# A change to a kernel

A Trainium2 kernel in raw Bass. Each change is traced through the code before it is run; then its result is given, and at the end why.

## The inputs

From the reference program:

~~~python
D_MODEL = 1024
BATCH = 1
SEQ = 256
DEPTH = 2
PLE_DIM = 256
N_EVEN = (DEPTH + 1) // 2
N_ODD = DEPTH // 2
DA_HEADS = 4
DA_HEAD_DIM = 64
DA_V_DIM = 2 * DA_HEAD_DIM
DA_QK_WIDTH = DA_HEADS * 2 * DA_HEAD_DIM
DA_WIDTH = DA_HEADS * DA_V_DIM
HG_HEADS = 4
HG_KDIM = 128
HG_VDIM = 128
HG_KWIDTH = HG_HEADS * HG_KDIM
HG_WIDTH = HG_HEADS * HG_VDIM
HG_CHUNK = 64
DL_HEADS = 16
DL_HEAD_DIM = D_MODEL // DL_HEADS
DL_PAIRS = ((128, 1), (512, 4), (2048, 16))
FFN_DIM = 4 * D_MODEL
ROPE_THETA = 500000.0
ROT_DIM = 64 // 4
ALPHA = (2 * DEPTH) ** 0.25
BETA = (8 * DEPTH) ** -0.25
LN_EPS = 1e-5
Q_BLOCK = 128
GRID_W = 64
CTX_LEN = 256
HEAD_DIM = 64
GLA_HEADS = 4
NA_HEADS = 6
SWA_HEADS = 6
SWA_KV_HEADS = 2
GLA_W = GLA_HEADS * HEAD_DIM
NA_W = NA_HEADS * HEAD_DIM
SWA_W = SWA_HEADS * HEAD_DIM
SWA_KV_W = SWA_KV_HEADS * HEAD_DIM
MIX_WIDTH = GLA_W + NA_W + SWA_W
GLA_RANK = 16
GLA_TAU = 16.0
GLA_CHUNK = 64
NA_KH = 8
NA_KW = 16
NA_QW = 16
NA_CB = NA_KW + NA_QW
def setup_inputs(seed=0):
    out = dict(first_inputs(seed))
    for name, value in second_inputs(seed + 1).items():
        if name != "x":
            out[name + "_2"] = value
    return out
def setup_inputs(seed=0):
    import zlib
    import numpy as np
    out = dict(_drawn_inputs(seed))
    spreads = {}
    factors = {'da_lambda': 8.0,
     'da_subln_g': 8.0,
     'hg_lb_logits': 8.0,
     'hg_norm_g': 8.0,
     'ple_norm_g': 4.135,
     'norm_mix_2': 4.272,
     'norm_ffn_2': 3.006,
     'gla_wa2_f_2': 2.898,
     'gla_norm_2': 8.0,
     'na_rpb_2': 8.0,
     'swa_sink_2': 8.0}
    for name, (base, spread) in spreads.items():
        noise = np.random.default_rng([zlib.crc32(name.encode()), seed]).standard_normal(out[name].shape)
        drawn = base * np.exp(spread * noise) if base else spread * noise
        out[name] = jnp.asarray(drawn.astype(out[name].dtype))
    for name, factor in factors.items():
        out[name] = (out[name] * factor).astype(out[name].dtype)
    return out
~~~

## The kernel

This version passes the check below. Parts that the changes do not touch are left out, as marked.

~~~python
import math
from contextlib import ExitStack
import numpy as np
import concourse.bass as bass
from concourse import mybir
from concourse.alu_op_type import AluOpType as ALU
F32 = mybir.dt.float32
F32R = mybir.dt.float32r
U32 = mybir.dt.uint32
ACT = mybir.ActivationFunctionType
AX = mybir.AxisListType
P = 128
D = 1024
DC = D // P
# ... lines 15 to 18 left out
DEPTH = 2
# ... lines 20 to 27 left out
GRID_W = 64
# ... lines 29 to 32 left out
HD = 64
QSCALE = HD ** -0.5
NEG = -1e30
RPB_R, RPB_C = 15, 2 * GRID_W - 1
# ... lines 37 to 43 stand in the diff
    out["ident"] = np.eye(P)
    out["meanD"] = np.full((P, P), 1.0 / D)
    out["mean128"] = np.full((P, P), 1.0 / P)
    out["mean64"] = (p[:, None] // HD == p[None, :] // HD) / HD
    def rotation(half):
        r = np.zeros((P, P))
        for m in range(P):
            base, d = m // HD * HD, m % HD
            if d < half:
                r[base + d + half, m] = -1.0
            elif d < 2 * half:
                r[base + d - half, m] = 1.0
# ... lines 56 to 58 left out
    d = p % HD
# ... lines 60 to 65 left out
    row, col = (t // GRID_W).astype(np.float32), (t % GRID_W).astype(np.float32)
    ang2 = np.concatenate([row[:, None] * inv2, col[:, None] * inv2], -1).astype(np.float32)
# ... lines 68 to 90 left out
class Queue:
    def __init__(self, nc, eng, sem):
        self.nc, self.eng, self.sem, self.n, self.seen = nc, eng, sem, 0, {}
    def wait(self, *tokens):
        for t in tokens:
            if t is None:
                continue
            sem, val, key = t
            if self.seen.get(key, 0) < val:
                self.eng.wait_ge(sem, val)
                self.seen[key] = val
    def done(self, ins):
        ins.then_inc(self.sem, 1)
        self.n += 1
        return (self.sem, self.n, id(self))
    def now(self):
        return (self.sem, self.n, id(self)) if self.n else None
class Program:
    def __init__(self, nc, ctx, io):
# ... lines 110 to 126 left out
        self.high = sb(ctx, "high", SPLIT, TB * P, dt=F32R)
        self.low = sb(ctx, "low", SPLIT, TB * P, dt=F32R)
        self.X = sb(ctx, "X", DC, T2)
        self.XH = sb(ctx, "XH", DC, T2, dt=F32R)
        self.XL = sb(ctx, "XL", DC, T2, dt=F32R)
# ... lines 132 to 136 left out
        self.mod = sb(ctx, "mod", 2, 48, 2)
# ... lines 138 to 143 left out
        self.bank = [ctx.enter_context(nc.psum_tensor(f"bank{i}", [P, 512], F32)) for i in range(8)]
        self.read = [None] * 8
        self.turn = {"gemm": 0, "score": 0, "turned": 0, "out": 0}
        self.first = {"gemm": 0, "score": 2, "turned": 4, "out": 6}
        self.blocks = []
        self.tile_seen, self.split, self.freed = -1, 0, 0
        self.sq_read, self.rs_read, self.pt_read, self.T_read = [None] * 2, [None] * 2, [None] * 2, [None] * 3
        self.tmp_read, self.xh_read = [None] * 4, None
# ... lines 152 to 154 left out
        self.fillers = []
# ... lines 156 to 158 left out
    def load_consts(self, ctx, names, s, waits=()):
        self.pool.wait(*waits)
        for name in names:
            self.c[name] = self.sb(ctx, f"c{s}_{name}", CONST[name].shape[1])
            self.nc.gpsimd.dma_start(self.c[name][:, :], self.io[name]).then_inc(self.s_start[s], 16)
            self.n_loads[s] += 16
        self.const_waits = (self.s_start[s], self.n_loads[s])
    def need_consts(self):
        if self.const_waits is not None:
# ... lines 168 to 175 stand in the diff
                self.fillers.pop(0)
    def finish(self, filler):
        while filler in self.fillers:
            self.fill(0.01)
    def scratch(self, n):
        w = n // SEQ
        self.turn_tmp = (self.turn_tmp + w - 1) // w * w
        parts = [(self.turn_tmp + j) % 4 for j in range(w)]
        self.turn_tmp += w
        def read(token):
            for part in parts:
                self.tmp_read[part] = token
        return self.TMP[:, parts[0] * SEQ:parts[0] * SEQ + n], [self.tmp_read[part] for part in parts], read
    def col(self, name, i=0, n=1):
        o, w = PARAMS[name]
        return self.par[:, o + i:o + i + n]
    def take(self, pool):
        b = self.first[pool] + self.turn[pool] % 2
        self.turn[pool] += 1
        self.pe.wait(self.read[b])
        self.read[b] = None
        return b
    def fence(self):
        queues = [self.pe, self.act, self.dve, self.pool]
        marks = [q.now() for q in queues]
        for q in queues:
            q.wait(*marks)
    def split_tile(self, t):
        nc, r, o = self.nc, t % RING, t % SPLIT
        raw, high, low = self.ring[:, r, :], self.high[:, o, :], self.low[:, o, :]
        nc.scalar.wait_ge(self.s_tile[r], 16 * (t // RING + 1))
        if t >= SPLIT:
            nc.scalar.wait_ge(self.s_free, t - SPLIT + 1)
        nc.scalar.copy(high, raw).then_inc(self.s_high, 1)
        nc.vector.wait_ge(self.s_high, t + 1)
        nc.vector.tensor_tensor(low, raw, high.bitcast(F32), ALU.subtract).then_inc(self.s_low, 1)
    def weights(self, requests):
        at = len(self.blocks)
# ... lines 214 to 224 stand in the diff
        return self.high[:, tile % SPLIT, s], self.low[:, tile % SPLIT, s]
    def matmul(self, *a, hold=False, **kw):
        mm = self.nc.tensor.matmul(*a, **kw)
        done = len(self.blocks) // TB if not hold else (len(self.blocks) - 1) // TB
        if self.freed < done:
            mm.then_inc(self.s_free, 1)
            self.freed += 1
        return mm
    def last_matmul(self, *a, **kw):
        return self.pe.done(self.nc.tensor.matmul(*a, **kw))
    def product(self, out, name, layer, col, ks, moving):
        return self.products([out], [(name, layer, col)], ks, moving)[0]
    def products(self, outs, columns, ks, moving):
        n, tokens = len(ks), []
        for i, c in enumerate(ks):
            for out, (name, layer, col) in zip(outs, columns):
                wh, wl = self.weights([(name, layer, c, col)])
                xh, xl = moving(c)
                self.matmul(out, wh, xh, hold=True, start=(i == 0), stop=False)
                self.matmul(out, wh, xl, hold=True, start=False, stop=False)
                if i < n - 1:
                    self.matmul(out, wl, xh, start=False, stop=False)
                else:
                    tokens.append(self.last_matmul(out, wl, xh, start=False, stop=True))
        return tokens
# ... lines 250 to 262 left out
def on(q, waits, fn, *a, **kw):
    q.wait(*waits)
    return q.done(fn(*a, **kw))
SEQS = slice(CTX, T2)
# ... lines 267 to 273 left out
        k.fillers = [first, context_norm(k), second]
# ... lines 275 to 293 left out
def split(k, src, waits, high, low):
    nc = k.nc
    th = on(k.act, [*waits, k.xh_read], nc.scalar.copy, high, src)
    return on(k.dve, [*waits, th], nc.vector.tensor_tensor, low, src, high.bitcast(F32), ALU.subtract)
def split_x(k, i, waits):
    return split(k, k.X[:, i, SEQS], waits, k.XH[:, i, SEQS], k.XL[:, i, SEQS])
def moving_x(k, toks, s=SEQS):
    def get(c):
        k.pe.wait(toks[c] if isinstance(toks, list) else toks)
        return k.XH[:, c, s], k.XL[:, c, s]
    return get
def rows_x(k, toks):
    def get(c, tile):
        k.pe.wait(toks[c] if isinstance(toks, list) else toks)
# ... lines 308 to 310 left out
class Mean:
    def __init__(self, k, n, stat, count=DC, square=True, pool="out"):
        self.k, self.n, self.stat, self.square, self.count = k, n, stat, square, count
        self.bank, self.added, self.summed, self.waiting = k.take(pool), 0, 0, None
        self.token = None
    def add(self, x, tok):
        k = self.k
        if self.square:
# ... lines 319 to 328 left out
            self.waiting = (x, tok, j)
        else:
            self.flush()
            self.waiting = (x, tok, None)
    def flush(self):
        k = self.k
        if self.waiting is None:
            return
        x, tok, j = self.waiting
        self.waiting = None
# ... lines 339 to 348 left out
def rsqrt_of(k, mean, eps_col, r=0):
# ... lines 350 to 352 left out
    k.read[b] = t = on(k.act, [t, k.rs_read[r]], nc.scalar.activation, rs, k.bank[b][:, 0:mean.n], ACT.Ln,
                       bias=k.c["cols"][:, eps_col:eps_col + 1])
    return on(k.act, [t], nc.scalar.activation, rs, rs, ACT.Exp, scale=-0.5)
def layer_norm(k, g, b, layer, mean):
    nc = k.nc
    bank, t = mean.end()
    k.fill(1)
    squares = Mean(k, SEQ, k.c["meanD"][:, :])
    for i in range(DC // 2):
        xs = k.X[:, 2 * i:2 * i + 2, SEQS]
        m = k.bank[bank][:, 0:SEQ].unsqueeze(1).to_broadcast([P, 2, SEQ])
        k.read[bank] = tc = on(k.dve, [t], nc.vector.tensor_tensor, xs, xs, m, ALU.subtract)
        squares.add(k.X[:, 2 * i, SEQS], tc)
        squares.add(k.X[:, 2 * i + 1, SEQS], tc)
    t = rsqrt_of(k, squares, 0)
    k.fill(5)
    out = []
    started = []
    def finish_chunk():
        i, x, bias, ts = started.pop(0)
        xh, xl = k.XH[:, i, SEQS], k.XL[:, i, SEQS]
        th = on(k.act, [ts, k.xh_read], nc.scalar.activation, xh, x, ACT.Identity, bias=bias)
        tl = on(k.dve, [th], nc.vector.scalar_tensor_tensor, xl, x, bias, xh.bitcast(F32), ALU.add, ALU.subtract)
        k.x_ready[i] = on(k.pool, [tl], nc.gpsimd.tensor_scalar, x, x, bias, None, ALU.add)
        out.append(tl)
    for i in range(DC):
        x = k.X[:, i, SEQS]
        ts = on(k.dve, [t], nc.vector.scalar_tensor_tensor, x, x, k.col(g, layer * DC + i), k.RS[:, 0, 0:SEQ],
                ALU.mult, ALU.mult)
        if len(started) == 2:
            finish_chunk()
        started.append((i, x, k.col(b, layer * DC + i), ts))
    while started:
# ... lines 386 to 392 stand in the diff
        means.append(Mean(k, math.prod(x.shape[1:]), stat, count=1))
# ... lines 394 to 400 stand in the diff
            rs = rs.rearrange("p (a t) -> p a t", t=SEQ)
        t = on(k.dve, [ready[i]], nc.vector.scalar_tensor_tensor, x, x, g(i), rs, ALU.mult, ALU.mult)
        k.rs_read[i] = t
        if gates is not None:
            t = on(k.dve, [t], nc.vector.tensor_tensor, x, x, gates[i], ALU.mult)
        out.append(split(k, x, [t], high[i], low[i]))
    return out
def rope(k, dst, rot, tok):
    nc = k.nc
    k.need_consts()
    b = k.take("gemm")
    k.pe.wait(tok)
    t = k.last_matmul(k.bank[b][:, 0:SEQ], rot[0], dst, start=True, stop=True)
    tmp, free, read = k.scratch(SEQ)
    t1 = on(k.dve, [t, *free], nc.vector.tensor_tensor, tmp, k.bank[b][:, 0:SEQ], rot[2], ALU.mult)
    k.read[b] = t1
    t2 = on(k.dve, [t], nc.vector.tensor_tensor, dst, dst, rot[1], ALU.mult)
    t = on(k.dve, [t1, t2], nc.vector.tensor_tensor, dst, dst, tmp, ALU.add)
    read(t)
    return t
def turn(k, blocks, PTi, toks, copy_on):
# ... lines 422 to 424 left out
    for pair in sorted({kt // 2 for kt, _, _ in blocks}):
        b = k.take("turned")
        mine = [x for x in blocks if x[0] // 2 == pair]
        for kt, qt, src in mine:
            o = (kt % 2) * SEQ + qt * P
            t_turned = k.pe.done(nc.tensor.transpose(k.bank[b][:, o:o + P], src, k.c["ident"][:, :]))
        have = {kt: min(q for a, q, _ in mine if a == kt) * P for kt, _, _ in mine}
# ... lines 432 to 436 left out
            t = on(q, [t_turned, k.pt_read[PTi]], copy, k.PT[:, PTi, kt * SEQ + q0:kt * SEQ + q0 + n],
                   k.bank[b][:, at:at + n])
# ... lines 439 to 445 stand in the diff
            scores_of(k, units[step], step)
        if 1 <= step <= n:
# ... lines 448 to 454 stand in the diff
            values_of(k, units[step - 2])
def scores_of(k, u, i):
# ... lines 457 to 460 left out
    if u["prepare"] is not None:
        k.pe.wait(*(u["prepare"]() or []))
    u["done"] = []
    for bank_cols, parts in u["scores"]:
        b = k.take("score")
        for (o, n, q, kk) in parts:
            t = k.last_matmul(k.bank[b][:, o:o + n], q, kk, start=(o == 0), stop=True, skip_group_check=True)
        u["done"].append((b, t))
def exponentials(k, u):
# ... lines 470 to 472 left out
    if u.get("nb") is not None:
        k.dve.wait(k.nb_ready[u["nb"]])
    rows, j = [], 0
    for (bank_cols, parts), (b, t) in zip(u["scores"], u["done"]):
        for (o, n, _, _), (To, bias, start, sink) in zip(parts, bank_cols):
            t_max = on(k.dve, [t], nc.vector.tensor_tensor_reduce, T[:, To:To + n], k.bank[b][:, o:o + n], bias, -1.0,
                       start, ALU.add, ALU.min, u["nm"][:, j:j + 1])
            rows.append((To, n, j, t_max))
            j += 1
        k.read[b] = t_max
    if u.get("nb") is not None:
        k.nb_read[u["nb"]] = t_max
    for To, n, j, t_max in rows:
        u["exp"] = on(k.act, [t_max], nc.scalar.activation, T[:, To:To + n], T[:, To:To + n], ACT.Exp,
                      bias=u["nm"][:, j:j + 1], scale=-1.0, accum_out=u["den"][:, j:j + 1])
    u["sink"] = sink
    if sink is not None:
        u["exp"] = on(k.act, [t_max], nc.scalar.activation, u["es"][:, 0:j + 1], u["nm"][:, 0:j + 1], ACT.Exp, bias=sink)
# ... lines 491 to 534 left out
        k.read[k.obank] = u["tok"][-1]
BIGNUM = 3.0e38
# ... lines 537 to 546 left out
def projections(k, name, layer, plan, toks, early=False):
    nc = k.nc
    rotate = None
    for first, *entry in plan:
# ... lines 551 to 555 left out
        n, done = s.stop - s.start, 0
        while done < len(dsts):
            group = range(done, min(done + (2 if early else 1), len(dsts)))
            early, done = False, group.stop
            banks = [k.take("gemm") for _ in group]
# ... lines 561 to 580 left out
    toks = k.x_toks
    for layer in range(DEPTH):
# ... lines 583 to 586 left out
        toks = layer_norm(k, "ln1_g", "ln1_b", layer, mean)
# ... lines 588 to 595 left out
def ffn1(k, layer, toks):
    nc = k.nc
    half = FFN // P // 2
    with ExitStack() as scope:
        hh, hl = (k.sb(scope, f"hidden_{n}{layer}", half, SEQ, dt=F32R) for n in ("high", "low"))
        hid_read = None
        for part in range(2):
            th = []
            products = []
            for i in range(half):
                if not products:
                    group = [i, i + 1] if (part, i) == (0, 0) else [i]
                    banks = [k.take("gemm") for _ in group]
                    products = list(zip(banks, k.products([k.bank[b][:, 0:SEQ] for b in banks],
# ... lines 610 to 627 left out
        k.xh_read = hid_read
# ... lines 629 to 638 left out
        k.read[b] = k.x_ready[i] = t
# ... lines 640 to 643 left out
    ph, pl = (k.sb(scope, f"p_{n}{layer}", PLE // P, SEQ, dt=F32R) for n in ("high", "low"))
# ... lines 645 to 662 left out
        k.read[b] = t = on(k.act, [t], nc.scalar.copy, e[:, i, :], k.bank[b][:, 0:SEQ])
# ... lines 664 to 669 left out
def add_embedding(k, scope, layer, e, toks):
    nc = k.nc
    gate = k.sb(scope, f"gate{layer}", DC, SEQ)
    gates = []
# ... lines 674 to 677 left out
        k.read[b] = t = on(k.act, [t], nc.scalar.activation, g, k.bank[b][:, 0:SEQ], ACT.Sigmoid)
        t = on(k.dve, [t, k.rs_read[1]], nc.vector.tensor_tensor, g, g, e[:, i, :], ALU.mult)
        gates.append(on(k.dve, [t, k.x_ready[i]], nc.vector.tensor_tensor, g, g, k.X[:, i, SEQS], ALU.add))
    k.xh_read = k.pe.now()
# ... lines 682 to 696 left out
def even_mixer(k, toks, cs):
    nc = k.nc
    with ExitStack() as scope:
# ... lines 700 to 709 left out
        for _ in projections(k, "ev_w_in", 0, [(0, chunks(qT), SEQS, QSCALE, ACT.Copy, rot, whole),
                                               (4, chunks(kT), SEQS, 1.0, ACT.Copy, rot, whole),
                                               (None, [8, 9, 10, 11], V, 0, range(2, 4))], toks, early=True):
# ... lines 713 to 716 left out
        rest = projections(k, "ev_w_in", 0, [(12, chunks(hq), SEQS, 1.0, ACT.Copy, None, None),
# ... lines 718 to 720 left out
        k.fillers.insert(0, rest)
        lp = k.col("lam", 0, 256)
        t0 = on(k.dve, [], nc.vector.tensor_tensor_reduce, lp[:, 0:64], lp[:, 0:64], lp[:, 64:128], 1.0, 0.0, ALU.mult,
                ALU.add, c[:, 0:1])
        t1 = on(k.dve, [], nc.vector.tensor_tensor_reduce, lp[:, 128:192], lp[:, 128:192], lp[:, 192:256], 1.0, 0.0,
                ALU.mult, ALU.add, c[:, 1:2])
# ... lines 727 to 729 left out
        t = on(k.dve, [t], nc.vector.tensor_scalar, k.neglam, k.neglam, -LAM_INIT, None, ALU.add)
        t_g = on(k.dve, [], nc.vector.tensor_scalar, g, k.col("sub_g"), 1.0 - LAM_INIT, None, ALU.mult)
        k.dve.wait(t_g)
        k.pe.wait(k.dve.now(), k.act.now())
        with ExitStack() as inner:
# ... lines 735 to 737 left out
            units, done = [], []
            for h in range(HEADS_E):
                sc = []
                for comp in range(2):
                    r = slice(HD * comp, HD * comp + HD)
                    parts = [(qt * SEQ, (qt + 1) * P, qT[r, h, qt * P:(qt + 1) * P], kT[r, h, 0:(qt + 1) * P])
                             for qt in range(NQ)]
                    bank_cols = [(comp * 512 + qt * SEQ, causal[:, qt, 0:(qt + 1) * P], BIGNUM, None)
                                 for qt in range(NQ)]
                    sc.append((bank_cols, parts))
# ... lines 748 to 754 stand in the diff
            lb, oml = k.small[:, 56:60], k.small[:, 60:64]
            t = on(k.dve, [], nc.vector.tensor_tensor, lb, k.col("lb", 0, 4), k.col("lb", 4, 4), ALU.subtract)
            on(k.act, [], nc.scalar.activation, flat(hq), flat(hq), ACT.Silu)
            on(k.act, [], nc.scalar.activation, flat(hg), flat(hg), ACT.Silu)
            t = on(k.act, [t], nc.scalar.activation, lb, lb, ACT.Sigmoid)
# ... lines 760 to 765 stand in the diff
                              [done[1], done[3]], [k.XH[:, s, SEQS] for s in pairs], [k.XL[:, s, SEQS] for s in pairs])
            scope_end(k)
        with ExitStack() as inner:
# ... lines 769 to 771 left out
        residual(k, "ev_w_out", 0, moving_x(k, [t for t in mixed for _ in range(2)]), range(DC), ALPHA, mean)
        k.xh_read = k.pe.now()
# ... lines 774 to 778 left out
def value_rows(k, name, layer, chunks, V, off, tiles, toks):
# ... lines 780 to 782 left out
    banks = [k.take(["gemm", "out"][i // 2]) for i in range(len(tiles))]
    t = k.rows_product([k.bank[b][:, 0:n] for b in banks], name, layer, chunks, DC,
                       lambda c, i: stationary(c, tiles[i]))
    for i, b in enumerate(banks):
        k.read[b] = on(k.act, [t], nc.scalar.copy, V[:, i, off:off + n], k.bank[b][:, 0:n])
    k.value_tok = k.read[banks[-1]]
def hgrn2(k, scope, q, f, g, V, lb, oml):
# ... lines 790 to 792 left out
    S = k.sb(scope, "hgrn_state", HEADS_E, 3, P)
    flat = lambda x: x[:, :, :].rearrange("p h t -> p (h t)")
    halves, out = [], []
    for half in range(2):
        s = slice(half * W // 2, (half + 1) * W // 2)
# ... lines 798 to 805 stand in the diff
    return out
def hgrn_decays(k, half, part, q, f, lb, oml):
    nc = k.nc
    v1, a1 = nc.vector, nc.scalar
    W = HEADS_E * SEQ // 2
    lf, kk, b, qi, ki, qo, ks, _ = part
    ch = lambda x: x.rearrange("p (c t) -> p c t", t=CH)
    for i in range(2):
        h, s = 2 * half + i, slice(i * SEQ, (i + 1) * SEQ)
        t = on(k.dve, [], v1.tensor_scalar, lf[:, s], f[:, s], oml[:, h:h + 1], lb[:, h:h + 1], ALU.mult, ALU.add)
    t = on(k.dve, [t], v1.tensor_scalar, kk, lf, -1.0, 1.0, ALU.mult, ALU.add)
    t = on(k.act, [t], a1.activation, lf, lf, ACT.Ln)
    yield
    t = on(k.dve, [t], v1.tensor_tensor_scan, b, k.keep[:, :], lf, 0.0, ALU.mult, ALU.add)
    mid = ch(b)[:, :, CH // 2 - 1:CH // 2].to_broadcast([P, W // CH, CH])
    end = ch(b)[:, :, CH - 1:CH].to_broadcast([P, W // CH, CH])
# ... lines 822 to 827 left out
    yield
# ... lines 829 to 835 left out
    yield
def hgrn_heads(k, half, part, S, V, g, ahead):
# ... lines 838 to 843 left out
    k.pe.wait(k.dve.now())
# ... lines 845 to 857 left out
    k.read[b0] = ta
# ... lines 859 to 865 left out
    k.read[bt] = tk = on(k.act, [t], a1.copy, turned, k.bank[bt][:, :])
# ... lines 867 to 869 left out
    for c in range(n_chunks - 1):
# ... lines 871 to 876 left out
        for h in range(2):
            add, state = k.bank[bs][:, h * P:(h + 1) * P], S[:, 2 * half + h, :, :]
            if c == 0:
                ts = on(k.dve, [t], v1.tensor_copy, state[:, c, :], add)
            else:
                ts = on(k.dve, [t, k.dve.now()], v1.scalar_tensor_tensor, state[:, c, :], state[:, c - 1, :],
                        dc[:, h * n_chunks + c:h * n_chunks + c + 1], add, ALU.mult, ALU.add)
        k.read[bs] = ts
    next(ahead, None)
    k.fill(3)
    k.pe.wait(ta, ts)
    oT = hd(kk)
    bo = k.take("turned")
# ... lines 890 to 898 left out
    k.read[bo] = t = on(k.act, [t], a1.copy, kk, k.bank[bo][:, :])
    next(ahead, None)
    s, mixed = slice(2 * half, 2 * half + 2), slice(4 + 2 * half, 6 + 2 * half)
    return rms_heads(k, [oT], k.c["mean128"][:, :], lambda i: k.col("hg_g"), [g[:, s, :]], 0, [t],
                     [k.XH[:, mixed, SEQS]], [k.XL[:, mixed, SEQS]])
def odd_mixer(k, toks):
    nc = k.nc
    with ExitStack() as scope:
        qT, kT = k.sb(scope, "odd_q", DC, SEQ), k.sb(scope, "odd_k", DC, SEQ)
        V = k.sb(scope, "odd_v", NQ, D)
        mh, ml = (k.sb(scope, f"odd_mixed_{n}", DC, SEQ, dt=F32R) for n in ("high", "low"))
# ... lines 910 to 913 left out
        for _ in projections(k, "od_w_in", 0, [(None, [2 * DC + 4 * half + i for i in range(4)], V, 512 * half, range(2, 4))
                                               for half in range(2)], toks):
            pass
        t_values = k.value_tok
        heads = [projections(k, "od_w_in", 0, [(c, [qT[:, c, :]], SEQS, QSCALE, ACT.Copy, rot, whole),
# ... lines 919 to 927 stand in the diff
            r, c = head_rows(h), h // 2
# ... lines 929 to 941 stand in the diff
        mean = Mean(k, SEQ, k.c["meanD"][:, :], square=False)
        residual(k, "od_w_out", 0, moving, range(DC), ALPHA, mean)
        k.xh_read = k.pe.now()
        scope_end(k)
# ... lines 946 to 952 stand in the diff
        out = k.bank[b][:, 0:512]
        for c in range(DC):
            wh, wl = k.weights([("w_mod_2", layer, c, 4 * i + j) for j in range(4)])
            k.matmul(out, cs[:, c, :], wh, hold=True, start=(c == 0), stop=False)
            if c < DC - 1:
                k.matmul(out, cs[:, c, :], wl, start=False, stop=False)
# ... lines 959 to 976 stand in the diff
    ccv = cc.rearrange("p (c s) -> p c s", s=2)
    t = on(k.act, [], nc.scalar.activation, cc, cc, ACT.Silu)
# ... lines 979 to 981 left out
def context_norm(k):
    mean = Mean(k, CTX, k.c["meanD"][:, :], pool="score")
    for i in range(DC):
        mean.add(k.X[:, i, 0:CTX], None)
        yield 0.5
    t = rsqrt_of(k, mean, 1, 1)
    k.context_toks = modulate(k, 0, "norm_mix", 0, [0], 0, 1, t)
def modulate(k, layer, norm, section, sides, lo, r, t):
    nc = k.nc
    sh, sc = (k.mod[:, layer, section + o:section + o + DC, :] for o in (0, DC))
    gs = k.gs[:, :].rearrange("p (c s) -> p c s", s=2)
    g = k.col(norm, layer * DC, DC).unsqueeze(2).to_broadcast([P, DC, 2])
    tg = on(k.dve, [k.mod_ready], nc.vector.tensor_scalar, gs, sc, 1.0, None, ALU.add)
    tg = on(k.dve, [tg], nc.vector.tensor_tensor, gs, gs, g, ALU.mult)
    started, out = [], [None] * DC
    def finish_part():
        i, s, shift, tmp, ts, read = started.pop(0)
        xh, xl = k.XH[:, i, s], k.XL[:, i, s]
        th = on(k.act, [ts, k.xh_read], nc.scalar.activation, xh, tmp, ACT.Identity, bias=shift)
        out[i] = on(k.dve, [th], nc.vector.scalar_tensor_tensor, xl, tmp, shift, xh.bitcast(F32), ALU.add, ALU.subtract)
        read(out[i])
    for i in range(DC):
        for side in sides:
            s = slice(side * CTX, (side + 1) * CTX)
            tmp, free, read = k.scratch(CTX)
            ts = on(k.dve, [t, tg, *free], nc.vector.scalar_tensor_tensor, tmp, k.X[:, i, s], gs[:, i, side:side + 1],
# ... lines 1008 to 1010 left out
            started.append((i, s, sh[:, i, side:side + 1], tmp, ts, read))
# ... lines 1012 to 1019 left out
def gated_residual(k, name, layer, moving, ks, gate, lo, mean):
    nc = k.nc
    for i in range(DC):
        b = k.take("gemm")
        t = k.product(k.bank[b][:, 0:T2 - lo], name, layer, i, ks, moving)
        for side in range(lo // CTX, 2):
            s = slice(side * CTX, (side + 1) * CTX)
            t2 = on(k.dve, [t], nc.vector.scalar_tensor_tensor, k.X[:, i, s],
                    k.bank[b][:, side * CTX - lo:(side + 1) * CTX - lo], k.mod[:, layer, gate + i, side:side + 1],
                    k.X[:, i, s], ALU.mult, ALU.add)
        k.read[b] = t2
        if mean is not None:
            mean.add(k.X[:, i, lo:T2], t2)
def second_block(k, mean):
    nc = k.nc
    for layer in range(DEPTH):
# ... lines 1036 to 1039 left out
        k.xh_read = k.pe.now()
        toks = modulated_norm(k, layer, "norm_ffn", 24, lo, mean)
        mean = swiglu(k, layer, lo, toks)
    t = rsqrt_of(k, mean, 1)
    with ExitStack() as scope:
        y = k.sb(scope, "y", DC, SEQ)
        for i in range(DC):
            t2 = on(k.dve, [t], nc.vector.scalar_tensor_tensor, y[:, i, :], k.X[:, i, SEQS], k.col("final", i),
# ... lines 1048 to 1051 left out
def swiglu(k, layer, lo, toks):
    nc = k.nc
    n, half = T2 - lo, DFF // P // 2
    with ExitStack() as scope:
        hh, hl = (k.sb(scope, f"hidden2_{x}{layer}", half, n, dt=F32R) for x in ("high", "low"))
        hid_read = None
        for part in range(2):
# ... lines 1059 to 1076 stand in the diff
                read(t)
                th.append(t)
            def moving(c):
# ... lines 1080 to 1085 left out
            hid_read = k.pe.now()
        k.xh_read = hid_read
        scope_end(k)
    return mean
def token_mixers(k, layer, lo, mean):
    nc = k.nc
    if layer == 0:
        toks = modulated_norm(k, layer, "norm_mix", 0, CTX, mean)
        k.pe.wait(k.context_toks[-1])
    else:
        toks = modulated_norm(k, layer, "norm_mix", 0, 0, mean)
    with ExitStack() as scope:
        sb = lambda n, *shape: k.sb(scope, f"{n}{layer}", *shape)
        nq, nk, sq, sk = sb("nq", 3, T2), sb("nk", 3, T2), sb("sq", 3, T2), sb("sk", 1, T2)
        V = sb("v2", 4, 512)
        k.load_consts(scope, ["cos2", "sin2", "rot2", "window", "near"], 2 + layer, k.scope_marks)
        if layer > 0:
            k.pool.wait(k.pe.now())
        nc.gpsimd.dma_start(k.wa2[:, :], k.io["wa2"][layer]).then_inc(k.s_wa2, 16)
        rot = (k.c["rot2"][:, :], k.c["cos2"][:, :], k.c["sin2"][:, :])
        new, both = slice(lo, T2), slice(0, T2)
# ... lines 1107 to 1109 left out
        with ExitStack() as inner:
# ... lines 1111 to 1113 left out
            for _ in project((6, chunks(gg, 2, new), new, 1.0, ACT.Silu, None, None), early=True):
                pass
            nc.scalar.preload_act_table_set(LNEXP)
            for _ in project((8, chunks(z, 1, both), both, 1.0, ACT.Copy, None, None),
                             (0, chunks(gq, 2, new), new, QSCALE, ACT.Copy, None, None),
# ... lines 1119 to 1122 left out
            attentions = project((9, chunks(nq, 3, new), new, QSCALE, ACT.Copy, None, None),
                                 (12, chunks(nk, 3, both), both, 1.0, ACT.Copy, None, None),
                                 (18, chunks(sq, 3, new), new, QSCALE, ACT.Copy, rot, x_part),
                                 (21, chunks(sk, 1, both), both, 1.0, ACT.Copy, rot, x_part),
                                 (None, [15, 16, 17, 22], V, 0, range(4)))
            k.fillers.insert(0, attentions)
            k.act.wait(k.dve.now())
# ... lines 1130 to 1140 stand in the diff
        k.nb_read = [on(k.pool, [], nc.gpsimd.memset, k.NB[:, :, :], 0.0)] * 2
        k.nb_ready = [None] * 2
        k.SW = sb("swapped", T2)
        window, near = view(k.c["window"], 0, NQ, T2), view(k.c["near"], 0, NQ, SEQ)
# ... lines 1145 to 1152 stand in the diff
                for h in range(6):
                    c, r = h // 2, head_rows(h)
                    keys = CTX if side == 0 else T2
                    prepare, nb = None, None
                    if kind == 0:
                        q, kk, vo = nq, nk[:, c, :], h * HD
                        start, sink = BIGNUM, None
                        if side:
                            if 1 <= h < NA_H - 1:
                                prepare = lambda h=h: near_bias(k, layer, h + 1, near)
                            nb = h % 2
# ... lines 1164 to 1169 stand in the diff
                    if not side:
                        bias = [zeros, zeros]
                    sc = []
                    for qt in range(NQ):
                        qs = q[r, c, side * CTX + qt * P:side * CTX + (qt + 1) * P]
                        sc.append(([(qt * 512, bias[qt], start, sink)], [(0, keys, qs, kk[r, 0:keys])]))
                    at = (2 + 3 * kind + c, slice(side * CTX, (side + 1) * CTX))
                    units.append(dict(prepare=prepare, scores=sc, diff=False, first=h % 2 == 0, last=h % 2 == 1, at=r,
                                      nb=nb, v=lambda kt, vo=vo: V[:, kt, vo:vo + HD], tok=done,
                                      store=lambda bank, t, at=at: split(k, bank, [t], k.XH[:, at[0], at[1]],
                                                                         k.XL[:, at[0], at[1]])))
        attend(k, units)
# ... lines 1182 to 1195 stand in the diff
    nb = k.NB[:, h % 2, :].rearrange("p (a b) -> p a b", b=512)
    k.pool.wait(k.nb_read[h % 2])
    for row in range(SEQ // GRID_W):
        qt, r = row // 2, slice((row % 2) * GRID_W, (row % 2 + 1) * GRID_W)
        dst = nb[r, qt, CTX:T2].rearrange("p (a b) -> p a b", b=GRID_W)
        nc.gpsimd.dma_start(dst, k.io["rpb"][layer, h, 7 - row:7 - row + SEQ // GRID_W].rearrange("a c n -> c a n")).then_inc(s, 16)
    k.bias_count[h % 2] += 64
    nc.gpsimd.wait_ge(s, k.bias_count[h % 2])
    t = on(k.pool, [], nc.gpsimd.tensor_tensor, nb[:, :, CTX:T2], nb[:, :, CTX:T2], near, ALU.add)
    k.nb_ready[h % 2] = t
def gla(k, scope, layer, lo, q, kT, z, V, o):
    nc = k.nc
    n_chunks = T2 // CH
    buf = lambda name, *shape: k.sb(scope, f"gla{layer}_{name}", *shape)
    decay = [buf(name, T2)[:, :] for name in ("log_decay", "sum", "sum_from_end")]
    sets = [[buf(f"{name}{i}", T2)[:, :] for name in ("q", "k_in", "k_out")] + [k.small[:, 80 + 8 * i:88 + 8 * i]]
            for i in range(2)]
# ... lines 1213 to 1222 stand in the diff
            t_zero = on(k.pool, [k.pe.now()], nc.gpsimd.memset, AT, 0.0)
        o_tokens[pair] = gla_unit(k, lo, d, pair, V, o, sets[i % 2], keT, AT, S, tokens, t_zero, ahead, share,
                                  o_tokens[pair])
        free[i % 2] = k.pe.now()
        tokens = (list(ahead) or [None])[-1]
    return o_tokens
def gla_decays(k, layer, lo, d, pair, q, kT, z, decay, out, free, i):
# ... lines 1230 to 1236 left out
    bz = k.take("out")
    t = k.last_matmul(k.bank[bz][:, :], k.wa2[rows, pair * P:(pair + 1) * P], z[rows, 0, :], start=True, stop=True)
    k.read[bz] = t = on(k.act, [t, k.dve.now()], a1.activation, la, k.bank[bz][:, :], ACT.Identity,
                        bias=k.col("ba", (layer * 2 + d) * 2 + pair))
    t1 = on(k.dve, [t, k.act.now()], v1.scalar_tensor_tensor, b, la, -1.0, la, ALU.mult, ALU.min)
    t1 = on(k.act, [t1], a1.activation, b, b, ACT.Exp)
    t1 = on(k.act, [t1], a1.activation, b, b, ACT.Ln, bias=k.c["cols"][:, 2:3])
    yield None
    t = on(k.dve, [t1], v1.scalar_tensor_tensor, la, la, 0.0, b, ALU.min, ALU.subtract)
    t = on(k.dve, [t], v1.tensor_tensor_scan, b, k.keep[:, 0:T2], la, 0.0, ALU.mult, ALU.add)
    if d == 1:
        t = on(k.dve, [t], v1.tensor_tensor, la, la, b, ALU.subtract)
        t = on(k.dve, [t], v1.tensor_tensor, ch(b_end), ch(la), ch(b)[:, :, CH - 1:CH].to_broadcast([P, n_chunks, CH]),
               ALU.add)
        b = b_end
    edge = slice(CH - 1, CH) if d == 0 else slice(0, 1)
    td = on(k.dve, [t], v1.tensor_tensor, ch(la), ch(b), ch(b)[:, :, edge].to_broadcast([P, n_chunks, CH]), ALU.subtract)
# ... lines 1254 to 1256 left out
    yield None
# ... lines 1258 to 1262 left out
def gla_unit(k, lo, d, pair, V, o, inputs, keT, AT, S, tokens, t_zero, ahead, share, t_out):
# ... lines 1264 to 1273 left out
    k.read[bt] = tk = on(k.act, [t], a1.copy, keT, k.bank[bt][:, :].rearrange("p (a f) -> p a f", f=P))
# ... lines 1275 to 1289 left out
        k.read[b0] = ta
# ... lines 1291 to 1294 left out
    banks = [k.take("out"), k.take("out")]
# ... lines 1296 to 1301 left out
    for n, c in enumerate(order[:-1]):
        add = k.bank[banks[c % 2]][:, c // 2 * P:(c // 2 + 1) * P]
# ... lines 1304 to 1309 left out
    k.read[banks[0]] = k.read[banks[1]] = ts
# ... lines 1311 to 1327 left out
        k.read[bo] = on(k.act, [t], a1.copy, dst, k.bank[bo][:, lo:T2])
    else:
        k.read[bo] = on(k.dve, [t, t_out], v1.tensor_tensor, dst, dst, k.bank[bo][:, lo:T2], ALU.add)
# ... lines 1331 to 1334 left out
    k.tiles = tiles
# ... lines 1336 to 1353 left out
def kernel(**inputs):
# ... lines 1355 to 1367 left out
    toks = lambda a: _np.transpose(chunked(a), (2, 1, 0))
# ... lines 1369 to 1392 left out
    low = _np.zeros((DEPTH, D, P), _np.float32)
# ... lines 1394 to 1397 left out
    tiles = -(-n_blocks // (TB * RING)) * RING
# ... lines 1399 to 1403 left out
    for i, (name, layer, kc, col) in enumerate(k.blocks):
# ... lines 1405 to 1408 left out
def build(nc, io, tiles):
    ctx = ExitStack()
    with ctx:
# ... lines 1412 to 1414 left out
        for s in k.s_tile:
            nc.tensor.wait_ge(s, 16 * tiles // RING)
        nc.tensor.wait_ge(k.s_low, k.split)
    return k
~~~

## The check

Each version is built for the chip and then run in the instruction-level simulator with its race detector on. The run must end, and the outputs must be finite and agree with the reference within bounds. A version can fail by a data race, a semaphore race, a deadlock, NaN or inf, wrong values, a read of memory that it has not written, or a refusal by the build. The simulator fills memory that was never written with NaN and refuses most reads of bytes that still belong to an earlier tile.

## Change 1, to the kernel above

~~~diff
--- before.py
+++ after.py
@@ -37,7 +37,7 @@
 TB = 8
 RING = 5
 SPLIT = 4
-AHEAD = 2
+AHEAD = 3
 def consts():
     p = np.arange(P)
     out = {}
@@ -168,8 +168,8 @@
             for q in (self.pe, self.dve, self.pool):
                 q.eng.wait_ge(*self.const_waits)
             self.const_waits = None
-    def fill(self, us):
-        while self.fillers and us > 0:
+    def fill(self, us, of=None):
+        while self.fillers and us > 0 and (of is None or self.fillers[0] in of):
             try:
                 us -= next(self.fillers[0])
             except StopIteration:
@@ -214,11 +214,11 @@
         self.blocks += requests
         tile, o = at // TB, at % TB
         assert o + len(requests) <= TB
+        while self.split <= min(tile + AHEAD, self.tiles - 1) and self.freed >= self.split - SPLIT + 1:
+            self.split_tile(self.split)
+            self.split += 1
+        assert self.split > tile
         if tile > self.tile_seen:
-            while self.split <= min(tile + AHEAD, self.tiles - 1):
-                assert self.split < SPLIT or self.freed >= self.split - SPLIT + 1, (self.split, self.freed)
-                self.split_tile(self.split)
-                self.split += 1
             self.nc.tensor.wait_ge(self.s_low, tile + 1)
             self.tile_seen = tile
         s = slice(o * P, (o + len(requests)) * P)
@@ -386,7 +386,7 @@
         finish_chunk()
     k.rs_read[0] = ts
     return out
-def rms_heads(k, o, stat, g, gates, eps_col, toks, high, low):
+def rms_heads(k, o, stat, g, gates, eps_col, toks, high, low, between=None):
     nc = k.nc
     means, out = [], []
     for x, t in zip(o, toks):
@@ -394,7 +394,10 @@
         means[-1].add(x, t)
     means[-1].flush()
     ready = [rsqrt_of(k, m, eps_col, i) for i, m in enumerate(means)]
-    k.fill(4)
+    if between is None:
+        k.fill(4)
+    else:
+        between()
     for i, x in enumerate(o):
         rs = k.RS[:, i, 0:means[i].n]
         if len(x.shape) == 3:
@@ -439,7 +442,7 @@
         out.append(t)
         k.read[b] = t
     return out, t_turned
-def attend(k, units, fill=0.0):
+def attend(k, units, fill=0.0, of=None):
     n = len(units)
     for step in range(n + 2):
         if step < n:
@@ -448,7 +451,7 @@
             normalise(k, units[step - 1])
         if step < n:
             exponentials(k, units[step])
-        k.fill(fill)
+        k.fill(fill, of)
         if 1 <= step <= n:
             transposes_of(k, units[step - 1])
         if step >= 2:
@@ -748,7 +751,7 @@
                 units.append(dict(prepare=None, scores=sc, diff=True, first=True, last=True, at=slice(0, P),
                                   v=lambda kt, h=h: V[:, kt, h * P:(h + 1) * P], tok=done,
                                   store=lambda bank, t, h=h: on(k.act, [t], nc.scalar.copy, o[:, h, :], bank)))
-            attend(k, units, 7.0)
+            attend(k, units, 7.0, [rest])
             k.finish(rest)
             k.xh_read = k.pe.now()
             flat = lambda buf: buf[:, :, :].rearrange("p h t -> p (h t)")
@@ -760,6 +763,7 @@
             t_f = on(k.act, [], nc.scalar.activation, flat(hf), flat(hf), ACT.Sigmoid)
             t = on(k.dve, [t], nc.vector.tensor_scalar, oml, lb, -1.0, 1.0, ALU.mult, ALU.add)
             nc.scalar.preload_act_table_set(LNEXP)
+            k.fill(6)
             k.dve.wait(t, t_f)
             pairs = [slice(0, 2), slice(2, 4)]
             mixed = rms_heads(k, [o[:, s, :] for s in pairs], k.c["mean128"][:, :], lambda i: g, None, 0,
@@ -798,8 +802,8 @@
         part = [x[:, s] for x in full]
         decays = hgrn_decays(k, half, part, flat(q)[:, s], flat(f)[:, s], lb, oml)
         halves.append((part, decays))
-    list(halves[0][1])
-    k.fill(8)
+    for _ in halves[0][1]:
+        k.fill(3)
     for half, (part, _) in enumerate(halves):
         ahead = halves[1][1] if half == 0 else iter(())
         out += hgrn_heads(k, half, part, S, V, g, ahead)
@@ -919,9 +923,13 @@
                                                (DC + c, [kT[:, c, :]], SEQS, 1.0, ACT.Copy, rot, whole)], toks)
                  for c in range(DC)]
         k.fillers = heads + k.fillers
-        def prepare(c):
-            k.finish(heads[c])
-            return [k.dve.now()]
+        ready = {}
+        def prepare(h):
+            c = (h + 1) // 2
+            if c < DC and c not in ready:
+                k.finish(heads[c])
+                ready[c] = k.dve.now()
+            return [ready[h // 2]]
         mask = view(k.c["dilated"], 0, NQ, SEQ)
         units, done = [], []
         for h in range(HEADS_O):
@@ -929,13 +937,13 @@
             parts = [(qt * SEQ, (qt + 1) * P, qT[r, c, qt * P:(qt + 1) * P], kT[r, c, 0:(qt + 1) * P])
                      for qt in range(NQ)]
             bank_cols = [(qt * SEQ, mask[:, qt, 0:(qt + 1) * P], BIGNUM, None) for qt in range(NQ)]
-            units.append(dict(prepare=(lambda c=c: prepare(c)) if h % 2 == 0 else None, scores=[(bank_cols, parts)],
+            units.append(dict(prepare=lambda h=h: prepare(h), scores=[(bank_cols, parts)],
                               diff=False, first=h % 2 == 0, last=h % 2 == 1, at=r,
                               v=lambda kt, h=h: V[:, kt, h * HD:(h + 1) * HD], tok=done,
                               store=lambda bank, t, c=c: split(k, bank, [t], mh[:, c, :], ml[:, c, :])))
         k.pe.wait(t_values)
         k.xh_read = None
-        attend(k, units, 3.0)
+        attend(k, units, 3.0, heads)
         def moving(c):
             k.pe.wait(done[c])
             return mh[:, c, :], ml[:, c, :]
@@ -946,7 +954,18 @@
     return mean
 def modulations(k, layer, cs, row):
     nc = k.nc
-    row_read = [None, None]
+    row_read, waiting = [None, None], None
+    def turn_rows(i, t):
+        b = k.take("gemm")
+        k.pe.wait(t)
+        for j in range(4):
+            t = k.pe.done(nc.tensor.transpose(k.bank[b][:, 4 * j:4 * j + 4], row[0:4, i % 2, j * P:(j + 1) * P],
+                                              k.c["ident"][0:4, 0:4]))
+        row_read[i % 2] = t
+        bias = k.col("b_mod", 48 * layer + 4 * i, 4).unsqueeze(2).to_broadcast([P, 4, 2])
+        m, parts = k.mod[:, layer, 4 * i:4 * i + 4, :], k.bank[b][:, 0:16].rearrange("p (c s) -> p c s", s=4)
+        t = on(k.dve, [t], nc.vector.tensor_tensor, m, parts[:, :, 0:2], bias, ALU.add)
+        k.read[b] = k.mod_ready = on(k.dve, [t], nc.vector.tensor_tensor, m, m, parts[:, :, 2:4], ALU.add)
     for i in range(12):
         k.pe.wait(k.c_ready)
         b = k.take("gemm")
@@ -959,18 +978,12 @@
             else:
                 t = k.last_matmul(out, cs[:, c, :], wl, start=False, stop=True)
         k.read[b] = t = on(k.act, [t, row_read[i % 2]], nc.scalar.copy, row[0:4, i % 2, :], k.bank[b][0:4, :])
+        if waiting is not None:
+            turn_rows(*waiting)
+        waiting = (i, t)
         yield 3.5
-        b = k.take("gemm")
-        k.pe.wait(t)
-        for j in range(4):
-            t = k.pe.done(nc.tensor.transpose(k.bank[b][:, 4 * j:4 * j + 4], row[0:4, i % 2, j * P:(j + 1) * P],
-                                              k.c["ident"][0:4, 0:4]))
-        row_read[i % 2] = t
-        bias = k.col("b_mod", 48 * layer + 4 * i, 4).unsqueeze(2).to_broadcast([P, 4, 2])
-        m, parts = k.mod[:, layer, 4 * i:4 * i + 4, :], k.bank[b][:, 0:16].rearrange("p (c s) -> p c s", s=4)
-        t = on(k.dve, [t], nc.vector.tensor_tensor, m, parts[:, :, 0:2], bias, ALU.add)
-        k.read[b] = k.mod_ready = on(k.dve, [t], nc.vector.tensor_tensor, m, m, parts[:, :, 2:4], ALU.add)
-        yield 0.5
+    turn_rows(*waiting)
+    yield 0.2
 def split_conditions(k, cs):
     nc = k.nc
     cc = k.col("cc", 0, 16)
@@ -1059,18 +1072,19 @@
             th = []
             for i in range(half):
                 col = part * half + i
-                bg, bu = k.take("gemm"), k.take("gemm")
-                banks = [k.bank[b][:, 0:n] for b in (bg, bu)]
+                bg = k.take("gemm")
                 columns = [(w, layer, col) for w in ("w_gate_2", "w_up_2")]
                 x = moving_x(k, toks, slice(lo, T2))
                 if col == 0:
-                    tg, tu = k.products(banks, columns, range(DC), x)
+                    bu = k.take("gemm")
+                    tg, tu = k.products([k.bank[b][:, 0:n] for b in (bg, bu)], columns, range(DC), x)
                 else:
-                    tg = k.products(banks[:1], columns[:1], range(DC), x)[0]
+                    tg = k.product(k.bank[bg][:, 0:n], *columns[0], range(DC), x)
                 tmp, free, read = k.scratch(n)
                 k.read[bg] = tg = on(k.act, [tg, *free], nc.scalar.activation, tmp, k.bank[bg][:, 0:n], ACT.Silu)
                 if col > 0:
-                    tu = k.products(banks[1:], columns[1:], range(DC), x)[0]
+                    bu = k.take("gemm")
+                    tu = k.product(k.bank[bu][:, 0:n], *columns[1], range(DC), x)
                 k.read[bu] = t = on(k.dve, [tg, tu], nc.vector.tensor_tensor, tmp, tmp, k.bank[bu][:, 0:n], ALU.mult)
                 t = on(k.act, [t, hid_read], nc.scalar.copy, hh[:, i, :], tmp)
                 t = on(k.dve, [t], nc.vector.tensor_tensor, hl[:, i, :], tmp, hh[:, i, :].bitcast(F32), ALU.subtract)
@@ -1130,11 +1144,15 @@
             k.dve.wait(k.act.now())
             k.pe.wait(k.act.now())
             o_tokens = gla(k, inner, layer, lo, gq, gk, z, GV, o)
-            k.finish(attentions)
-            k.xh_read = k.pe.now()
+            def rest():
+                k.finish(attentions)
+                k.xh_read = k.pe.now()
+                return k.act.now(), k.dve.now()
+            projected = []
             mixed = rms_heads(k, [o[:, p, new] for p in range(2)], k.c["mean64"][:, :],
                               lambda i: k.col("gla_norm", layer * 2 + i), [gg[:, i, new] for i in range(2)], 1,
-                              o_tokens, [k.XH[:, i, new] for i in range(2)], [k.XL[:, i, new] for i in range(2)])
+                              o_tokens, [k.XH[:, i, new] for i in range(2)], [k.XL[:, i, new] for i in range(2)],
+                              between=lambda: projected.extend(rest()))
             scope_end(k)
         attention_buffers(k, scope, f"mix{layer}")
         k.NB = sb("nb", 2, 1024)
@@ -1145,8 +1163,8 @@
         zeros = window[:, 0, 0:CTX]
         for h in range(2):
             near_bias(k, layer, h, near)
-        swap_keys(k, sk)
-        k.pe.wait(k.act.now(), k.dve.now())
+        swapped = swap_keys(k, sk, projected)
+        k.pe.wait(*projected)
         units, done = [], []
         for kind in range(2):
             for side in range(lo // CTX, 2):
@@ -1164,6 +1182,7 @@
                             bias = [k.NB[:, h % 2, qt * 512:(qt + 1) * 512] for qt in range(NQ)]
                     else:
                         kv = h // SWA_G
+                        prepare = lambda: [swapped]
                         q, kk, vo = sq, k.SK[(kv, h % 2)], 384 + kv * HD
                         start, sink = k.negsink[:, layer * 6 + h:layer * 6 + h + 1], k.col("sink", layer * 6 + h)
                         bias = [window[:, qt, :] for qt in range(NQ)]
@@ -1182,14 +1201,14 @@
         scope_end(k)
         k.pe.wait(k.dve.now())
     return [None] * DC
-def swap_keys(k, sk):
+def swap_keys(k, sk, toks):
     nc = k.nc
     base = sk[:, 0, :]
     other = k.SW[:, :]
-    t = on(k.dve, [], nc.vector.tensor_copy, other[0:HD, :], base[HD:P, :])
+    on(k.dve, toks, nc.vector.tensor_copy, other[0:HD, :], base[HD:P, :])
     t = on(k.dve, [], nc.vector.tensor_copy, other[HD:P, :], base[0:HD, :])
-    k.pe.wait(t)
     k.SK = {(0, 0): base, (1, 1): base, (0, 1): other, (1, 0): other}
+    return t
 def near_bias(k, layer, h, near):
     nc = k.nc
     s = k.s_bias[h % 2]
@@ -1213,10 +1232,11 @@
     keT, AT, S = (buf(n, *shape)[:] for n, shape in (("keT", (4, P)), ("A", (2, 4, P)), ("state", (n_chunks - 1, P))))
     free, o_tokens = [None, None], [None, None]
     nc.tensor.wait_ge(k.s_wa2, k.wa2_loads)
-    share = 6.0 if layer == 0 else 4.0
+    share = 4.5 if layer == 0 else 3.0
     units = [(d, pair) for d in range(2) for pair in range(2)]
     steps = [gla_decays(k, layer, lo, *units[i], q, kT, z, decay, sets[i % 2], free, i) for i in range(4)]
-    tokens = list(steps[0])[-1]
+    for tokens in steps[0]:
+        k.fill(share)
     for i, (d, pair) in enumerate(units):
         ahead = steps[i + 1] if i < 3 else iter(())
         if pair == 0:
~~~

### Trace

1. The diff, in order.
- `AHEAD` 2→3; `weights` splits on every call. Touches `high`/`low` slots t%4, `s_high`, `s_low`, `s_free`.
- `fill`/`attend` gain `of`; even `attend` gets `[rest]`, odd gets `heads`.
- `rms_heads` gains `between`, in place of `fill(4)`.
- Even mixer: `k.fill(6)` after the table preload.
- `hgrn2`: `fill(3)` after each decay step instead of `fill(8)` at the end.
- Odd `prepare(h)`: prepares pair (h+1)//2 early, uses `ready`.
- `modulations`: transposes deferred by one trip (pool gemm, `row`, `k.mod`).
- `swiglu`: second gemm bank taken later.
- `token_mixers`: attentions finished inside `rms_heads`; `projected` tokens; `swap_keys` returns its token.
- `gla`: fills between the first decay steps, smaller `share`.

2. Weight splitting. First call: tile 0, `split`=0, `freed`=0. Tiles 0 to 3 satisfy `freed >= split - 3` (0 >= -3, ..., 0 >= 0), so four tiles fill the four slots. Tile 4 needs `freed` 1. At tile 1, `len(blocks)`=9 gives (9-1)//8=1, so even where `last_matmul` ended tile 0 without an increment, the next held matmul supplies it. Tile 4 goes to slot 0 on a later call. In general tile t+3 uses slot (t-1)%4 and waits `s_free` at t, which is tile t-1 done. `assert self.split > tile` at tile n needs `freed >= n-3`; it is at least n-1. Holds.

3. Can the extra wait deadlock? ACT waits `s_free` only for increments already emitted, since `freed` is tested first. Every `s_free` wait therefore points backwards in emission order. Tile t+3 needs a ring slot whose earlier tile t-2 has already been split, and RING is 5. The DMA issue lines are left out, but their need is no tighter than before. DVE waits `s_high` at t+1, which follows ACT's `s_free` wait, so `low` is covered too.

4. `modulations`. i=0: the copy goes to `row[:,0]`, nothing is waiting, yield. i=1: product in one gemm bank, copy to `row[:,1]`, `k.read[b]` set, then `turn_rows(0)` takes the other bank and waits the copy of i=0. i=2: the copy waits `row_read[0]`, set in `turn_rows(0)`. i=11: `turn_rows(10)`, then after the loop `turn_rows(11)`. Each of the 12 groups reaches `k.mod` once. Could the second generator, whose `row_read` starts None, overwrite a row still being transposed? Its first copy waits a matmul issued after those transposes, and the Trainium skill's TensorE page states that matmuls complete in program order. Closed.

5. Filler timing. `context_norm` holds a "score" bank over its yields and writes `RS[:, 1]`. The two-head `rms_heads` computes RS rows 0 and 1 and then calls `fill(4)`. Can `context_norm` end inside it? Restricting `attend` to `[rest]` keeps `first` back. `fill(6)` takes two steps of 3.5 and `fill(4)` two more, so about 4 of 12 modulation steps are gone there, apart from fills in lines left out. The three decay fills take 3 (7). Each half of `hgrn_heads` takes 1+1+2: half 0 reaches 11, half 1 reaches 12 at its first `fill(3)`, and `context_norm` begins inside its second and ends inside the last `fill(4)`, where only RS row 0 is live. `layer_norm` then fills 1 and 5, which advance only `second`, with `layer_norm` using row 0. No `attend` falls between, so the score bank is not retaken by one. The change is safer here than filling through `attend`.

6. Removing fillers from both attends leaves more of `second` for later. A drain before layer 1 of the second block would be in left-out lines; layer_norm fills also consume it. No printed line shows it missing.

7. `fill(6)` after `preload_act_table_set(LNEXP)`: the fillers there use ACT copies, plus Square/Ln/Exp/Identity in `context_norm`, so no foreign table is needed. `t` and `t_f` are separate locals, still waited by `k.dve.wait(t, t_f)` afterwards.

8. `hgrn2` fills between steps: `hgrn_decays` keeps its own tokens in `t` and its `part` buffers belong to no filler. `hgrn_heads` opens with `k.pe.wait(k.dve.now())`. Half 1 already ran interleaved through `next(ahead, None)`, so the printed steps carry what they need; lines 822 to 835 are left out.

9. Odd `prepare`. h=0: c=0, finish `heads[0]`, return `ready[0]`. h=1: c=1 finished early, return `ready[0]`. h=2: `ready[1]`. h=7: c=4 finished, return `ready[3]`. h=15: c=8 is not below DC, return `ready[7]`, stored at h=13. `rope` ends each q and k column on DVE, and `ready[c]` is DVE's count after it. V is covered by `k.pe.wait(t_values)`. Names are bound by `h=h`. Closed.

10. `swiglu`. `product(out, *columns[0], range(DC), x)` unpacks to name, layer, col, matching the signature. bg then bu still alternate over the two gemm banks, and `take` waits `k.read`, set by the Silu and by the multiply. Block order is the same: gate and up together at col 0, separately otherwise.

11. `between`. The means' "out" banks have `k.read` set by the Ln activation before `between()`, so `value_rows` taking "out" waits properly. Attentions write nq, nk, sq, sk, V and `TMP`, not RS. Does `split` overwrite XH while projections still read it? `rest()` sets `k.xh_read = k.pe.now()` after `finish(attentions)`, and `split` reads `k.xh_read` afterwards. Closed.

12. The narrower PE wait. `projected` is ACT's and DVE's count after the attentions, so nq, nk, sq, sk and V are complete. The swapped copy is written later; who orders PE's read of `other`? `prepare = lambda: [swapped]` runs before each kind 1 score. `swapped` is the second copy's token; the first copy is earlier on DVE, a strict FIFO per the Trainium skill's TensorE page, and DVE's counter only reaches the second's value after both increments. The first copy waits `projected`.

13. Did the old wait also guard reused memory? DVE writes `T` over freed gla buffers. The last ACT read of `o` is the split copy, whose token `th` DVE waits before the subtraction. ACT's later writes wait `t_max`, which follows DVE's subtraction. `scope_end` is left out but unchanged. XH/XL from `mixed` reach the residual through the final `k.pe.wait(k.dve.now())`.

14. `gla`: `for tokens in steps[0]` leaves the last yielded value, as `list(...)[-1]` did. `bz` from "out" has its read recorded before the first yield, so `value_rows` may take it. `la` and `b` belong to no filler. A fill while `gla_unit` holds both out banks would be dangerous; its fill places are left out, while its `k.read[banks[0]]` line follows the loop.

15. Weighing: no fault follows from the printed lines. The riskiest new access is PE's read of the swapped keys, closed by `prepare = lambda: [swapped]`. The remaining doubt lies in filler positions inside left-out lines. The forecast is a pass.

Verdict before the run: it passes the check (chance of passing: 77 in 100).

### Result

The version passed the check.

## Why change 1 passed

A near version was refused by the build:

~~~text
AssertionError: (5, 1)
  line 713, in even_mixer: for _ in projections(k, "ev_w_in", 0, [(0, chunks(qT), SEQS, QSCALE, ACT.Copy, rot, whole),
  line 564, in projections: toks_out = k.products([k.bank[b][:, 0:n] for b in banks], [(name, layer, first + i) for i in group],
  line 241, in products: wh, wl = self.weights([(name, layer, c, col)])
  line 219, in weights: assert self.split < SPLIT or self.freed >= self.split - SPLIT + 1, (self.split, self.freed)
~~~

From that version to this one:

~~~diff
--- before.py
+++ after.py
@@ -215,9 +215,9 @@
         tile, o = at // TB, at % TB
         assert o + len(requests) <= TB
+        while self.split <= min(tile + AHEAD, self.tiles - 1) and self.freed >= self.split - SPLIT + 1:
+            self.split_tile(self.split)
+            self.split += 1
+        assert self.split > tile
         if tile > self.tile_seen:
-            while self.split <= min(tile + AHEAD, self.tiles - 1):
-                assert self.split < SPLIT or self.freed >= self.split - SPLIT + 1, (self.split, self.freed)
-                self.split_tile(self.split)
-                self.split += 1
             self.nc.tensor.wait_ge(self.s_low, tile + 1)
             self.tile_seen = tile
~~~

With `AHEAD = 3` and four slots, entering tile n asks for tile n+3, whose slot still holds tile n-1. Its split needs `freed >= n`. `last_matmul` never increments `s_free`, so where tile n-1 ends on one, the release comes only from the next `k.matmul`, here the next tile's first held matmul, through `(len(self.blocks) - 1) // TB`. That matmul is emitted after `weights` returns.

The near version's message `(5, 1)` is this case. Tile 5 is wanted on entering tile 2, `freed` is 1, and the old assertion asks for 2. Its loop ran only under `if tile > self.tile_seen`, with the release as an assertion.

The passing version makes `self.freed >= self.split - SPLIT + 1` part of the loop condition and retries on every call. Tile 5 is put off; the first held matmul of tile 2 raises `freed` to 2, and the next call splits it. `assert self.split > tile` still holds, since `freed` is at least n-1 on entering n and only n-3 is needed. ACT's `wait_ge(self.s_free, t - SPLIT + 1)` therefore always names an increment already emitted. The rule comes from the kernel's code and its own assertion. What the chip would do without that condition is not run.

The trace in hindsight. The forecast was right. Step 2 decided it: it found that a tile ended by `last_matmul` is released by the next held matmul, and that the split then falls to a later call. Its figures recount correctly: slot (t-1)%4, wait value t, `freed` at least n-1 against n-3. The near run's `(5, 1)` confirms the late release. Step 3's remark on the ring DMAs, step 6 on the remaining fillers, step 8 on the decay interleaving, step 13 on `T` and scope reuse, and step 14 on fills inside `gla_unit` rested on left-out lines. The pass settles those doubts for the simulator only.

To carry over. When a prefetch distance grows to one less than the number of slots, check on entering a tile whether the previous tile's release has already been emitted, especially where its last instruction does not carry the increment. If not, the prefetch can be retried after the release rather than demanded at the boundary.
